# A change to a kernel

A Trainium2 kernel in raw Bass. Each change is traced through the code before it is run; then its result is given, and at the end why.

## The inputs

From the reference program:

~~~python
D_MODEL = 1024
BATCH = 1
SEQ = 256
DEPTH = 1
CHUNK = 64
MEM_LEN = 256
FOX_HEADS = 8
FOX_HEAD_DIM = 64
FOX_WIDTH = FOX_HEADS * FOX_HEAD_DIM
POOL_WIDTH = D_MODEL - FOX_WIDTH
POOL_WINDOWS = (2, 4, 8, 16)
POOL_GROUPS = len(POOL_WINDOWS)
POOL_GROUP_DIM = POOL_WIDTH // POOL_GROUPS
IN_COLS = 3 * FOX_WIDTH + POOL_WIDTH + FOX_HEADS
MEM_HEADS = 4
MEM_HEAD_DIM = 128
MEM_WIDTH = MEM_HEADS * MEM_HEAD_DIM
D_FF = ((-(-8 * D_MODEL // 3) + 255) // 256) * 256
Q_BLOCK = 128
EPS = 1e-6
DEPTH_2 = 2
N_A_LAYERS = DEPTH_2 // 2
N_B_LAYERS = DEPTH_2 - N_A_LAYERS
HEAD_DIM = 64
N_HEADS = D_MODEL // (2 * HEAD_DIM)
D_FF_2 = 2816
CONV_WIDTH = 3
NORM_EPS = 1e-6
_drawn_inputs = setup_inputs
def setup_inputs(seed=0):
    out = dict(first_inputs(seed))
    for name, value in second_inputs(seed + 1).items():
        if name != "x":
            out[name + "_2"] = value
    return out
def setup_inputs(seed=0):
    import zlib
    import numpy as np
    out = dict(_drawn_inputs(seed))
    spreads = {}
    factors = {'g_q_fox': 3.135,
     'g_k_fox': 3.151,
     'g_mem_q': 6.713,
     'g_mem_kv': 4.337,
     'g_q_mem': 6.553,
     'g_k_mem': 6.325,
     'g_ffn': 5.26,
     'kv_norm_g_2': 28.392,
     'attn_subln_g_2': 39.512,
     'norm_g_2': 6.601,
     'attn_lambda_2': 8.0}
    for name, (base, spread) in spreads.items():
        noise = np.random.default_rng([zlib.crc32(name.encode()), seed]).standard_normal(out[name].shape)
        drawn = base * np.exp(spread * noise) if base else spread * noise
        out[name] = __import__('jax').numpy.asarray(drawn.astype(out[name].dtype))
    for name, factor in factors.items():
        out[name] = (out[name] * factor).astype(out[name].dtype)
    return out
~~~

## The kernel

This version passes the check below. Parts that the changes do not touch are left out, as marked.

~~~python
import math
from contextlib import ExitStack
import numpy as np
import concourse.bass as bass
from concourse import mybir
F32 = mybir.dt.float32
F32R = mybir.dt.float32r
ALU = mybir.AluOpType
ACT = mybir.ActivationFunctionType
AX = mybir.AxisListType
P = 128
S = 256
TOKS = S // P
D = 1024
KD = D // P
HALF = 512
FOX_H, FOX_DH = 8, 64
MEM_H, MEM_DH = 4, 128
DIFF_H, DIFF_DH = 8, 64
# ... lines 20 to 24 left out
RING = 3
UNIT = 2048
U_MEMKV, U_IN, U_OUT, U_MQ, U_MO = 0, 4, 12, 16, 18
U_FFN = (20, 53, 102, 143, 184)
U_CIN, U_COUT, U_KV, U_Q, U_O = 86, 98, 135, 176, 180
# ... lines 30 to 43 left out
ST = {n: i for i, n in enumerate(["mem", "h0", "h1", "h2", "h3", "y0", "h4", "y1", "h5", "y2", "h6", "y3",
# ... lines 45 to 56 left out
def build(nc, a, out):
    lambda_init = 0.8 - 0.6 * math.exp(-0.3)
    SUB_M = 1.0 / (1.0 - lambda_init) ** 2
    slopes = [2.0 ** (-8.0 * (h + 1) / DIFF_H) for h in range(DIFF_H)]
    ctx = ExitStack()
    with ctx:
        def sb(name, shape, dt=F32):
            return ctx.enter_context(nc.sbuf_tensor(name, shape, dt))
        def sem(name):
            return ctx.enter_context(nc.semaphore(name))
# ... lines 67 to 69 left out
        xhi = sb("xt_hi", [P, KD, S], F32R)
        xlo = sb("xt_lo", [P, KD, S], F32R)
        h = sb("h", [P, TOKS, D])
        nat = sb("nat", [P, TOKS, D])
        Z = sb("Z", [P, TOKS, 4 * HALF])
        QT = sb("QT", [P, 8, S])
        KT = sb("KT", [P, 8, S])
# ... lines 77 to 79 left out
        ahi = sb("act_hi", [P, 2 * S], F32R)
        alo = sb("act_lo", [P, 2 * S], F32R)
# ... lines 82 to 86 left out
        tmp = sb("tmp", [P, TOKS, HALF])
        gpost = sb("gpost", [P, 2, D])
        gains = sb("gains", [P, 176])
        grow1 = sb("grow1", [P, P])
        grow2 = sb("grow2", [P, P])
        ident = sb("ident", [P, P])
# ... lines 93 to 99 stand in the diff
        wfhi = sb("wf_hi", [P, KD, FOX_H], F32R)
        wflo = sb("wf_lo", [P, KD, FOX_H], F32R)
        bf = sb("b_forget", [P, FOX_H])
        lamp = sb("lamp", [P, 4, DIFF_DH])
# ... lines 104 to 106 left out
        RS = sb("row_rstd", [P, len(ST), TOKS])
        HS = sb("head_squares", [P, 5, 16])
        HV = sb("head_var", [P, 5, 16])
        HR = sb("head_rstd", [P, 5, 16])
# ... lines 111 to 117 stand in the diff
        linv = sb("exp_inv", [P, 32])
        scores = [work[:, 384 * i:384 * i + 384] for i in range(4)]
        probs = [work[:, 1536 + 384 * i:1920 + 384 * i] for i in range(4)]
# ... lines 121 to 137 left out
        B = [ctx.enter_context(nc.psum_tensor(f"B{i}", [P, HALF], F32)) for i in range(6)]
        T = [ctx.enter_context(nc.psum_tensor(f"T{i}", [P, HALF], F32)) for i in range(2)]
        PAIR = [(B[0], B[1]), (B[2], B[3]), (B[4], B[5])]
        TURN = [T[0], T[1], B[4], B[5]]
        GU = PAIR[2]
        w_loaded = [sem(f"w_loaded{s}") for s in range(RING)]
        w_hi, w_lo, w_used = sem("w_hi_written"), sem("w_lo_written"), sem("w_unit_used")
        in_mem = [sem(f"mem_tok{t}_in") for t in range(TOKS)]
        in_x, in_id, in_small, in_const = sem("x_in"), sem("ident_in"), sem("small_in"), sem("const_in")
        in_gain, in_mgain = sem("gain_rows_in"), sem("memory_gain_row_in")
        gain_T, gain_ok = sem("gains_turned"), sem("gains_ready")
        post_in = [sem(f"post_gain{i}_in") for i in range(2)]
        t_done, xt_hi, xt_lo = sem("chunk_turned"), sem("xt_hi_written"), sem("xt_lo_written")
        ssq, rstd = sem("row_squares_summed"), sem("row_rstd_ready")
        h_up = sem("h_part_updated")
        tok0_done = sem("sum_tok0_half_done")
        mq_tok0 = sem("memory_queries_tok0_done")
        ev_a, ev_d = sem("group_evacuated_tok0"), sem("group_evacuated_tok1")
# ... lines 156 to 163 stand in the diff
                                                    sem("exp_done"), sem("probs_turned"), sem("probs_T_out"),
# ... lines 165 to 170 stand in the diff
                                                  sem("act_hi_written"), sem("act_lo_written"))
        conv_p, conv_t, conv_u, conv_c, conv_x = (sem("conv_product_ready"), sem("conv_turned"), sem("conv_u_out"),
                                                  sem("conv_taps_summed"), sem("conv_x_ready"))
        dve_step, act_step, pool_step = sem("dve_step"), sem("act_step"), sem("pool_step")
# ... lines 175 to 181 stand in the diff
        HN_D = 5
        @block.sync
        def _(sp):
            def load(u, slot, parts):
                if not (isinstance(u, int) and u < RING):
                    sp.wait_ge(w_lo, u - RING + 1)
                for dst, src in parts:
                    sp.dma_start(dst, src).then_inc(w_loaded[slot], 16)
            def k_unit(u, w, k0, col):
                v = w.rearrange("(k p) f -> p k f", p=P)
                r = raw[u % RING][:, :].rearrange("p (k c) -> p k c", k=4)
                load(u, u % RING, [(r[:, i:i + 2, :], v[:, k0 + i:k0 + i + 2, col:col + HALF]) for i in (0, 2)])
# ... lines 194 to 240 left out
        def _(pool):
# ... lines 242 to 253 left out
                for c in range(2):
                    pool.dma_start(grow2[r:r + 1, 64 * c:64 * c + 64], a[n]).then_inc(in_gain, 16)
            pool.dma_start(grow2[47:48, :], a["g_q_mem"]).then_inc(in_gain, 16)
# ... lines 257 to 262 stand in the diff
            with nc.allow_non_contiguous_dma(reason="8 columns of w_in"):
                pool.dma_start(wf[:, :, :], a["w_in"][0].rearrange("(k p) f -> p k f", p=P)[:, :, 2048:2056])\
                    .then_inc(in_small, 16)
            pool.dma_start(bf[:, :], a["b_forget"][0].partition_broadcast(P)).then_inc(in_small, 16)
            pool.dma_start(wpool[:, :, :], a["w_pool"][0].rearrange("g c d -> c g d")).then_inc(in_small, 16)
            pool.dma_start(lamp[:, :, :], a["attn_lambda_2"][0].partition_broadcast(P)).then_inc(in_small, 16)
            for dst, name in ((tri, "c_tri"), (foxmask, "c_mask"), (dist, "c_dist"), (sel, "c_sel"), (cnt16, "c_cnt")):
                full = (slice(None),) * len(dst.shape)
                pool.dma_start(dst[full], a[name][full]).then_inc(in_const, 16)
# ... lines 272 to 276 left out
            def windows():
                pool.wait_ge(pt_out, 2)
                pool.wait_ge(in_const, 80)
                for g, w in enumerate(WINDOWS):
                    if g == 0:
                        pool.wait_ge(pads_ok, 3)
                    src = poolT[:, g, :]
                    for level in range(g + 1):
                        d = 1 << level
                        dst = win[level % 2]
                        link(pool.tensor_tensor(dst[:, PAD:PAD + S], src[:, PAD:PAD + S], src[:, PAD - d:PAD + S - d],
                                                ALU.add))
                        src = dst
# ... lines 290 to 294 left out
            def rsqrt(dst, var, src, scale, eps, done):
                link(pool.tensor_scalar(var, src, scale, eps, ALU.mult, ALU.add))
                pool.tensor_tensor(dst, var, mhalf[:, 0:dst.shape[1]], ALU.pow).then_inc(done, 1)
            def row_stat(name, m=1.0):
                s = ST[name]
                for t in range(TOKS):
                    pool.wait_ge(ssq, 4 * s + 2 * t + 2)
                    v = SV[:, s, t:t + 1]
                    link(pool.tensor_tensor(v, SS[:, s, t, 0:1], SS[:, s, t, 1:2], ALU.add))
                    rsqrt(RS[:, s, t:t + 1], v, v, m / D, m * EPS, rstd)
            def head_stat(n, count, dh, m=1.0):
                pool.wait_ge(hn_sum, n + 1)
# ... lines 307 to 312 stand in the diff
            head_stat(1, TOKS * FOX_H, FOX_DH)
            head_stat(2, TOKS * FOX_H, FOX_DH)
            windows()
            row_stat("h1")
            for t in range(TOKS):
# ... lines 318 to 321 left out
                pool.tensor_tensor(HR[:, 3, c], HV[:, 3, c], RS[:, ST["h1"], t:t + 1].to_broadcast([P, MEM_H]),
                                   ALU.mult).then_inc(hn_r, 1)
# ... lines 324 to 327 left out
            for n, g in enumerate((2, 4)):
                pool.wait_ge(ev_a, EV_CIN + g + 1)
                pool.wait_ge(ev_d, EV_CIN + g + 1)
                pool.tensor_tensor(conv_places[g - 1], conv_places[g - 1], conv_places[g], ALU.mult).then_inc(conv_p, 1)
            row_stat("y1")
            post_gain(2, 0, 5)
# ... lines 334 to 340 stand in the diff
            for g in range(2):
                c = slice(8 * g, 8 * g + 8)
                l0 = lsum[:, 16 * g:16 * g + 16].rearrange("p (h c t) -> p c t h", c=2, t=2)[:, 0]
                pool.wait_ge(at_e, D_E + 16 * (g + 1))
                e = epsl[:, c].rearrange("p (t h) -> p t h", t=2)
                link(pool.tensor_tensor(e, l0, l0, ALU.mult))
                pool.tensor_scalar(epsl[:, c], epsl[:, c], SUB_M * EPS, 0.0, ALU.mult, ALU.add).then_inc(eps_l, 1)
# ... lines 348 to 357 left out
        def _(act):
# ... lines 359 to 367 left out
            def split_at(*units):
                for u in units:
                    if u < UNITS:
                        split(u, u % RING, u // RING)
            def turned_hi(name, gain_cols, t, k0=0, k1=KD):
                for k in range(k0, min(k1, CHUNKS[name])):
# ... lines 374 to 376 left out
                    act.activation(xhi[:, k, t * P:t * P + P], TURN[k // 2][:, (k % 2) * P:(k % 2) * P + P], ACT.Copy,
                                   scale=gains[:, g:g + 1]).then_inc(xt_hi, 1)
# ... lines 379 to 401 left out
            def evac(e, u_last, dst, pair, stat):
                act.wait_ge(w_used, u_last + 1)
                act.wait_ge(rstd, 2 * ST[stat] + 1)
                act.activation(dst, pair[0][:, :], ACT.Copy, scale=RS[:, ST[stat], 0:1]).then_inc(ev_a, 1)
            def head_square(n, src, e):
                act.wait_ge(ev_a, e + 1)
                act.wait_ge(ev_d, e + 1)
# ... lines 409 to 418 stand in the diff
            act.wait_ge(gain_ok, 2)
            turned_hi("mem", lambda k: G_MEMKV + k, 0)
            split_at(1)
            tok_squares("mem", lambda t, half: nat[:, t, half * HALF:half * HALF + HALF], 0, [(in_mem[0], 16)] * 2)
            turned_hi("mem", lambda k: G_MEMKV + k, 1)
            split_at(2)
            tok_squares("mem", lambda t, half: nat[:, t, half * HALF:half * HALF + HALF], 1, [(in_mem[1], 16)] * 2)
            split_at(3, 4)
            evac(EV_MEMKV, 1, nat[:, 0, 0:HALF], PAIR[0], "mem")
# ... lines 428 to 441 stand in the diff
            split_at(8, 9)
            evac(EV_IN + 1, 7, Z[:, 0, 512:1024], PAIR[1], "h0")
            head_square(2, Z[:, :, 512:1024], EV_IN + 1)
            act.wait_ge(f_out, 3)
            act.activation(fl[:, 2, :], fl[:, 1, :], ACT.Exp, scale=-1.0).then_inc(f_act, 1)
            act.wait_ge(f_act, 1)
            act.activation(fl[:, 3, :], fl[:, 2, :], ACT.Ln, bias=1.0).then_inc(f_act, 1)
            act.wait_ge(lam_ok, 2)
            act.activation(lam4[:, 2:4], lam4[:, 0:2], ACT.Exp).then_inc(lam_ok, 1)
            split_at(10)
            heads_out(HT_KM, memKT[:, 0:2, :], G_KM)
            split_at(11)
            evac(EV_IN + 2, 9, Z[:, 0, 1024:1536], PAIR[2], "h0")
# ... lines 455 to 460 stand in the diff
            act.wait_ge(pads_ok, 3)
            act.activation(poolT[:, 0:2, PAD:PAD + S], T[0][:, :].rearrange("p (c t) -> p c t", c=2), ACT.Copy)\
                .then_inc(pt_out, 1)
            def probs_out(r0, i, cols):
                act.wait_ge(at_r, r0 + i + 1)
# ... lines 466 to 482 stand in the diff
            for t in range(TOKS):
                act.activation(nat[:, t, HALF:D], B[t][:, :], ACT.Copy).then_inc(py_out, 1)
# ... lines 485 to 489 left out
            for t in range(TOKS):
                act.wait_ge(*((w_used, U_MQ + 2) if t else (mq_tok0, 1)))
                act.wait_ge(rstd, 2 * ST["h1"] + t + 1)
                act.wait_ge(hn_sum, 3)
                act.activation(SQ[:, t * HALF:t * HALF + HALF], PAIR[0][t][:, :], ACT.Square,
                               scale=RS[:, ST["h1"], t:t + 1]).then_inc(hn_sq, 1)
# ... lines 496 to 498 left out
            for i in range(MEM_H + 1):
                if i < MEM_H:
                    act.wait_ge(at_x, M_X + i + 1)
                    for t in range(TOKS):
                        col = 2 * i + t
# ... lines 504 to 511 left out
            def ffn(f, stat, reader, gain, squares=True):
# ... lines 513 to 515 left out
                def gate_of(j, u, pair):
# ... lines 517 to 519 left out
                    for t in range(TOKS):
                        act.activation(gate[:, t, :], pair[t][:, 0:256], ACT.Silu,
                                       scale=RS[:, ST[stat], t:t + 1]).then_inc(gate_ok, 1)
# ... lines 523 to 546 left out
            def conv_u_out(p):
# ... lines 548 to 554 left out
                for k in (2 * p, 2 * p + 1):
                    ins = act.activation(convx[:, k, :], u[:, k % 2, :], ACT.Copy,
                                         scale=gains[:, G_CONV + 16 + k:G_CONV + 17 + k])
# ... lines 558 to 594 left out
            sum_squares("y3", "q", U_FFN[3] + 32)
            turned("q", lambda k: n2(1, 2) + k, U_Q, lambda t: h_squares("h7", "q", t))
            split_at(U_Q + 3)
            evac(EV_Q, U_Q + 1, Z[:, 0, 0:HALF], PAIR[0], "h7")
# ... lines 599 to 606 stand in the diff
            for i in range(DIFF_H + 1):
                if i < DIFF_H:
# ... lines 609 to 615 stand in the diff
                    o_squares(0, 0)
                    o_squares(0, 1)
# ... lines 618 to 628 left out
        def _(dve):
# ... lines 630 to 638 left out
            def split_at(*units):
                for u in units:
                    if u < UNITS:
                        split(u, u % RING)
# ... lines 643 to 662 left out
            def evac(e, u_last, dst, pair, stat):
                dve.wait_ge(w_used, u_last + 1)
                dve.wait_ge(rstd, 2 * ST[stat] + 2)
                dve.tensor_scalar(dst, pair[1][:, :], RS[:, ST[stat], 1:2], None, ALU.mult).then_inc(ev_d, 1)
# ... lines 667 to 670 left out
            def head_scale(n, x, heads, dh):
                dve.wait_ge(hn_r, n + 1)
                v = x.rearrange("p t (h d) -> p t h d", d=dh)
                for t in range(TOKS):
                    r = HR[:, n, t * heads:(t + 1) * heads].unsqueeze(2).to_broadcast([P, heads, dh])
                    dve.tensor_tensor(v[:, t], v[:, t], r, ALU.mult).then_inc(hn_x, 1)
# ... lines 677 to 686 stand in the diff
                    dve.wait_ge(*((w_used, u_last + 1) if t else (tok0_done, 2 * H_UP[reader] + half + 1)))
                    part = h[:, t, half * HALF:half * HALF + HALF]
                    dve.tensor_tensor(part, part, PAIR[half][t][:, :], ALU.add).then_inc(h_up, 1)
            def post_update(b, stat, reader, t):
# ... lines 691 to 694 left out
                for half in range(2):
                    c = slice(half * HALF, half * HALF + HALF)
                    dve.wait_ge(ssq, 4 * ST[stat] + 2 * t + half + 1)
# ... lines 698 to 709 left out
            dve.tensor_copy(gains[:, G_MEMKV:G_MEMKV + 8], T[0][:, 0:8]).then_inc(gain_ok, 1)
# ... lines 711 to 716 left out
            dve.tensor_copy(gains[:, 0:G_ROWS1], T[0][:, 0:G_ROWS1]).then_inc(gain_ok, 1)
            dve.tensor_copy(gains[:, G_ROWS1 + 8:G_ROWS1 + G_ROWS2], T[0][:, 136:128 + G_ROWS2]).then_inc(gain_ok, 1)
            dve.wait_ge(gain_ok, 4)
            for g, dh in ((G_QF, FOX_DH), (G_QM, MEM_DH)):
                dve.tensor_scalar(gains[:, g:g + 1], gains[:, g:g + 1], dh ** -0.5, None, ALU.mult).then_inc(gain_ok, 1)
            dve.wait_ge(gain_ok, 6)
# ... lines 723 to 754 stand in the diff
            split_at(10)
            heads_out(HT_KM, memKT[:, 2:4, :], G_KM)
            split_at(11)
            evac(EV_IN + 2, 9, Z[:, 1, 1024:1536], PAIR[2], "h0")
            heads_out(HT_QF, QT[:, 2:4, :], G_QF)
            split_at(12)
# ... lines 761 to 775 stand in the diff
            for i in range(FOX_H):
                dve.wait_ge(at_s, i + 1)
                if i >= 4:
                    dve.wait_ge(at_e, 2 * (i - 3))
                for t, c0, c1 in ((0, 0, 128), (1, 128, 384)):
                    dve.scalar_tensor_tensor(out=scores[i % 4][:, c0:c1], in0=B[i % 4][:, c0:c1],
# ... lines 782 to 788 stand in the diff
                dve.wait_ge(at_v, v0 + heads)
                r = linv[:, 0:count].rearrange("p (h t) -> p t h", t=2)
                for t in range(TOKS):
                    dve.tensor_tensor(nat[:, t, 0:HALF].rearrange("p (h d) -> p h d", d=dh),
                                      B[4 + t][:, :].rearrange("p (h d) -> p h d", d=dh),
                                      r[:, t].unsqueeze(2).to_broadcast([P, heads, dh]), ALU.mult).then_inc(at_o, 1)
# ... lines 795 to 906 left out
            for g in range(4):
# ... lines 908 to 912 left out
                evac(EV_KV + g, U_KV + 2 * g + 1, kv_places[g][:, 1, :], PAIR[KV_PAIR[g]], "h6")
            ffn(3, "h6", "ffn3", n2(1, 0))
            turned("q", lambda k: n2(1, 2) + k, U_Q, lambda t: post_update(3, "y3", "q", t))
            split_at(U_Q + 3)
# ... lines 917 to 924 stand in the diff
                dve.wait_ge(at_e, D_E + 4 * i + 4)
                link(dve.reciprocal(linv[:, l1], lsum[:, l1]))
                link(dve.scalar_tensor_tensor(out=linv[:, l0], in0=lsum[:, l0], scalar=lam4[:, 0:1], in1=linv[:, l1],
                                              op0=ALU.mult, op1=ALU.mult))
                for t, c0, c1 in ((0, 0, 128), (1, 128, 384)):
                    dve.scalar_tensor_tensor(out=p0[:, c0:c1], in0=p1[:, c0:c1],
                                             scalar=linv[:, 4 * i + t:4 * i + t + 1], in1=p0[:, c0:c1],
                                             op0=ALU.mult, op1=ALU.add).then_inc(at_a, 1)
            def o_sum(g, t):
# ... lines 934 to 938 left out
                dve.scalar_tensor_tensor(out=HV[:, 4, c], in0=HS[:, 4, c], scalar=SUB_M / (2 * DIFF_DH),
                                         in1=epsl[:, c], op0=ALU.mult, op1=ALU.add).then_inc(hn_sum, 1)
            def o_norm(g, t):
                c = slice(8 * g + 4 * t, 8 * g + 4 * t + 4)
                dve.wait_ge(hn_r, HN_D + 2 * g + t + 1)
# ... lines 944 to 964 stand in the diff
                if i == 6:
                    o_norm(0, 0)
# ... lines 967 to 980 left out
        def _(pe):
# ... lines 982 to 989 left out
            def product(bank, s, c, k, t, first, last):
                x = slice(t * P, t * P + P)
                pe.matmul(bank[:, :], xlo[:, k, x], whi[s][:, c], start=first, stop=False)
                pe.matmul(bank[:, :], xhi[:, k, x], wlo[s][:, c], start=False, stop=False)
                return pe.matmul(bank[:, :], xhi[:, k, x], whi[s][:, c], start=False, stop=last)
            def columns(k):
                return slice(k % 4 * HALF, k % 4 * HALF + HALF)
            def k_unit(u, banks, k0):
                pe.wait_ge(w_lo, u + 1)
                for k in range(k0, k0 + 4):
                    for t in range(TOKS):
                        ins = product(banks[t], u % RING, columns(k), k, t, k == 0, k == KD - 1)
                ins.then_inc(w_used, 1)
            def group(u, banks):
                k_unit(u, banks, 0)
                k_unit(u + 1, banks, 4)
            def first_group(u, name, banks, src, waits, halves=False, tok0=None):
                for j in range(2 if halves else 4):
                    turn(name, 0, j, src, waits)
                for t in range(TOKS):
                    for k in range(KD):
# ... lines 1011 to 1021 left out
                        if t == 0 and k in (5, 7):
                            turn(name, 1, k - 5, src, waits)
                            turn(name, 1, k - 4, src, waits)
            def last_group(u, banks):
                for t in range(TOKS):
                    for k in range(KD):
                        if t == 0 and k % 4 == 0:
                            pe.wait_ge(w_lo, u + k // 4 + 1)
                        ins = product(banks[t], (u + k // 4) % RING, columns(k), k, t, k == 0, k == KD - 1)
                        if t and k % 4 == 3:
                            ins.then_inc(w_used, 1)
                        if t == 0 and k in (0, KD - 1):
                            ins.then_inc(tok0_done, 1)
            def h_waits(reader):
                return lambda t, half: [(h_up, h_ready(reader, t, half))]
# ... lines 1037 to 1049 stand in the diff
                pe.wait_ge(ht_d, n + 1)
            pe.wait_ge(in_id, 16)
            pe.wait_ge(in_mgain, 16)
            pe.transpose(T[0][:, 0:8], grow2[0:8, :], ident[0:8, 0:8]).then_inc(gain_T, 1)
# ... lines 1054 to 1058 left out
            pe.transpose(T[0][:, 128:128 + G_ROWS2], grow2[0:G_ROWS2, :], ident[0:G_ROWS2, 0:G_ROWS2])\
                .then_inc(gain_T, 1)
            k_unit(U_MEMKV + 3, PAIR[1], 4)
# ... lines 1062 to 1078 stand in the diff
            heads_turn(HT_KM, nat)
            k_unit(U_IN + 5, PAIR[2], 4)
            t_free_heads(HT_KM)
            pe.wait_ge(hn_x, 4)
            heads_turn(HT_QF, Z[:, :, 0:512])
            evacuated(EV_IN)
            k_unit(U_IN + 6, PAIR[0], 0)
# ... lines 1086 to 1100 stand in the diff
            evacuated(EV_IN + 2)
            for b in range(2):
                for c in range(2):
                    for t in range(TOKS):
                        col = 1024 + (2 * b + c) * P
# ... lines 1106 to 1116 left out
            def fox_scores(i):
                c, r = i // 2, slice(64 * (i % 2), 64 * (i % 2) + 64)
                if i >= 4:
                    pe.wait_ge(at_m, 2 * (i - 3))
# ... lines 1121 to 1133 stand in the diff
            fox_scores(2)
            for i in range(FOX_H):
                pe.wait_ge(at_e, 2 * i + 2)
# ... lines 1137 to 1202 left out
            def ffn(f, reader, waits):
# ... lines 1204 to 1211 left out
                def down(slot, t, half, first=False, last=False):
                    hi, lo = (last_hi, last_lo) if last else (ahi, alo)
# ... lines 1214 to 1264 left out
            def conv_feed(p, is_b):
                if not is_b:
                    pe.wait_ge(conv_p, p // 2 + 1)
                    src = Z[:, :, 512:1024] if p < 2 else Z[:, :, 1536:2048]
                    if p >= 2:
                        pe.wait_ge(conv_x, p - 1)
                else:
                    evacuated(EV_CIN + (0 if p < 2 else 5))
                    src = Z[:, :, 0:512] if p < 2 else nat[:, :, 512:1024]
# ... lines 1274 to 1320 left out
            heads_turn(HT_KD + 1, Z[:, :, 512:1024])
            k_unit(U_KV + 7, PAIR[KV_PAIR[3]], 4)
            t_free_heads(HT_KD + 1)
# ... lines 1324 to 1362 stand in the diff
            first_group(U_O, "ao", PAIR[0], nat, lambda t, half: [(at_o, 4 + 2 * (half + 1) if half == 0 else 7 + t)],
                        halves=True)
# ... lines 1365 to 1370 left out
def constants():
    p, t = np.arange(P), np.arange(S)
    ones = np.float32(1.0)
    tri = np.stack([(j * P + p[:, None] <= t[None, :]) for j in range(TOKS)], axis=1).astype(np.float32)
# ... lines 1375 to 1383 stand in the diff
        "c_tri": tri,
        "c_mask": np.where(gap >= 0, 0.0, NEG).astype(np.float32),
        "c_dist": np.where(gap >= 0, -gap, NEG).astype(np.float32),
# ... lines 1387 to 1402 left out
~~~

## The check

Each version is built for the chip and then run in the instruction-level simulator with its race detector on. The run must end, and the outputs must be finite and agree with the reference within bounds. A version can fail by a data race, a semaphore race, a deadlock, NaN or inf, wrong values, a read of memory that it has not written, or a refusal by the build. The simulator fills memory that was never written with NaN and refuses most reads of bytes that still belong to an earlier tile.

## Change 1, to the kernel above

~~~diff
--- before.py
+++ after.py
@@ -93,7 +93,11 @@
         tri = sb("tri", [P, TOKS, S])
         foxmask = sb("foxmask", [P, 384])
         dist = sb("dist", [P, 384])
-        sel = tmp[0:FOX_H, :, :].rearrange("p t (h c) -> p (t h) c", c=P)
+        distr = sb("dist_rounded", [P, 384], F32R)
+        CK = 64 + FOX_H
+        sel = tmp[0:CK, :, :].rearrange("p t (h c) -> p (t h) c", c=P)
+        selr = [t[0:CK, :].rearrange("p (h c) -> p h c", c=P) for t in (ahi, alo)]
+        slopeI = [t[:, :].rearrange("p (h c) -> p h c", c=P) for t in (ahi, alo)]
         cnt16 = sb("cnt16", [P, 4, 16])
         wpool = sb("wpool", [P, 4, P])
         wf = sb("wf", [P, KD, FOX_H])
@@ -111,7 +115,9 @@
         mhalf = sb("minus_half", [P, 16])
         fl = sb("forget", [P, 4, 16])
         cn = sb("cum_nat", [P, TOKS, FOX_H])
-        cT = sb("cum_T", [FOX_H, S])
+        fT = sb("forget_T", [FOX_H, S])
+        logf = sb("log_f", [P, TOKS, CK])
+        cT = sb("cum_T", [CK, S], F32R)
         nmax = sb("neg_max", [P, 32])
         lsum = sb("exp_sum", [P, 32])
         epsl = sb("eps_sum2", [P, 16])
@@ -156,8 +162,9 @@
         hn_sq, hn_sum, hn_r, hn_x = sem("head_squared"), sem("head_summed"), sem("head_rstd"), sem("head_normed")
         ht, ht_a, ht_d = sem("heads_turned"), sem("heads_T_bank0_out"), sem("heads_T_bank1_out")
         wf_hi_s, wf_lo_s = sem("wf_hi_written"), sem("wf_lo_written")
-        f_done, f_out, f_act, f_log = sem("f_product"), sem("f_logit_out"), sem("f_exp_ln"), sem("f_log_ready")
-        c_done, c_out = sem("cumsum_done"), sem("cumsum_out")
+        f_done, f_raw, f_out, f_act, f_log = sem("f_product"), sem("f_product_out"), sem("f_logit_out"), sem("f_exp_ln"), sem("f_log_ready")
+        c_done, c_out, c_hi = sem("cumsum_done"), sem("cumsum_out"), sem("cumsum_hi_written")
+        logf_0, sel_ok = sem("log_f_zeroed"), sem("selectors_ready")
         pt_done, pt_out = sem("pool_turned"), sem("pool_T_out")
         mixed_ok, py_done, py_out = sem("pool_mixed"), sem("pool_product"), sem("pool_out")
         at_s, at_m, at_x, at_e, at_r, at_c, at_v = (sem("scores_done"), sem("scores_masked"), sem("row_max_ready"),
@@ -165,6 +172,7 @@
                                                     sem("values_done"))
         at_o, at_a = sem("attention_out"), sem("diff_probs_ready")
         pads_ok = sem("pool_pads_zero")
+        alibi_ok = sem("alibi_ready")
         eps_l = sem("eps_sum2_ready")
         lam_ok = sem("lambda_ready")
         gate_ok, act_ok, act_t, act_hi, act_lo = (sem("gate_ready"), sem("act_ready"), sem("act_turned"),
@@ -175,7 +183,7 @@
         out_done = sem("out_written")
         block = ctx.enter_context(nc.Block())
         M_S, M_X, M_E, M_R = FOX_H, 2 * FOX_H, 2 * FOX_H, FOX_H
-        D_S, D_M, D_X, D_E, D_R = M_S + MEM_H, 2 * FOX_H, M_X + MEM_H, M_E + 2 * MEM_H, M_R + MEM_H
+        D_S, D_X, D_E, D_R = M_S + MEM_H, M_X + MEM_H, M_E + 2 * MEM_H, M_R + MEM_H
         HT_KM, HT_QF, HT_KF, HT_QM, HT_KD, HT_QD = 0, 1, 2, 3, 4, 6
         FEED_U, FEED_B = (1, 2, 5, 6), (3, 4, 7, 8)
         EV_MEMKV, EV_IN, EV_CIN, EV_KV, EV_Q = 0, 2, 6, 12, 16
@@ -257,6 +265,7 @@
             pool.dma_start(grow2[48:49, :], a["g_k_mem"]).then_inc(in_gain, 16)
             pool.dma_start(grow1[0:96, :], a["norm_g_2"].rearrange("l i (k c) -> (l i k) c", c=P)).then_inc(in_gain, 16)
             pool.dma_start(grow1[96:120, :], a["conv_k_2"].rearrange("l w (k c) -> (l w k) c", c=P)).then_inc(in_gain, 16)
+            pool.memset(logf[:, :, :], 0.0).then_inc(logf_0, 1)
             pool.memset(mhalf[:, :], -0.5).then_inc(pool_step, 1)
             steps[0] += 1
             pool.wait_ge(pool_step, steps[0])
@@ -307,6 +316,9 @@
                 rsqrt(HR[:, n, 0:count], HV[:, n, 0:count], HS[:, n, 0:count], m / dh, m * EPS, hn_r)
             post_gain(0, 0, 1)
             post_gain(1, 0, 3)
+            pool.wait_ge(in_const, 80)
+            for g in range(2):
+                pool.tensor_copy(selr[g], sel[:, 4 * g:4 * g + 4, :]).then_inc(sel_ok, 1)
             row_stat("mem")
             head_stat(0, TOKS * MEM_H, MEM_DH)
             row_stat("h0")
@@ -334,7 +346,12 @@
             row_stat("h5")
             row_stat("y2", 4.0)
             post_gain(3, 1, 1)
+            pool.tensor_copy(distr[:, :], dist[:, :]).then_inc(alibi_ok, 1)
             row_stat("h6")
+            pool.wait_ge(w_used, U_FFN[3] + 32)
+            for i in range(DIFF_H):
+                pool.tensor_scalar(slopeI[i // 4][:, i % 4, :], ident[:, :], slopes[i], 0.0, ALU.mult, ALU.add)\
+                    .then_inc(alibi_ok, 1)
             row_stat("y3", 4.0)
             post_gain(4, 1, 3)
             row_stat("h7")
@@ -409,10 +426,10 @@
                 if n:
                     act.wait_ge(hn_sum, n)
                 act.activation(SQ[:, :].rearrange("p (t c) -> p t c", t=2), src, ACT.Square).then_inc(hn_sq, 1)
-            def heads_out(n, dst, gain_col=None, scale=1.0):
+            def heads_out(n, dst, gain_col=None, scale=1.0, bank=T[0]):
                 act.wait_ge(ht, 2 * n + 1)
                 g = scale if gain_col is None else gains[:, gain_col:gain_col + 1]
-                act.activation(dst, T[0][:, :].rearrange("p (c t) -> p c t", c=2), ACT.Copy, scale=g)\
+                act.activation(dst, bank[:, :].rearrange("p (c t) -> p c t", c=2), ACT.Copy, scale=g)\
                     .then_inc(ht_a, 1)
             split_at(0)
             act.dma_start(h[:, :, :], a["x"][0].rearrange("(t p) d -> p t d", p=P)).then_inc(in_x, 16)
@@ -428,14 +445,16 @@
             head_square(0, nat[:, :, 0:HALF], EV_MEMKV)
             split_at(5)
             act.wait_ge(gain_ok, 6)
+            act.wait_ge(in_small, 64)
+            act.activation(wfhi[:, :, :], wf[:, :, :], ACT.Copy).then_inc(wf_hi_s, 1)
             turned_hi("x", lambda k: G_MIX + k, 0)
             h_squares("h0", "x", 0)
             evac(EV_MEMKV + 1, 3, memV[:, 0, :], PAIR[1], "mem")
             turned_hi("x", lambda k: G_MIX + k, 1)
             split_at(6)
             h_squares("h0", "x", 1)
-            act.wait_ge(in_small, 64)
-            act.activation(wfhi[:, :, :], wf[:, :, :], ACT.Copy).then_inc(wf_hi_s, 1)
+            act.wait_ge(f_done, 1)
+            act.activation(fT[:, :], T[0][0:FOX_H, 0:S], ACT.Copy).then_inc(f_raw, 1)
             split_at(7)
             evac(EV_IN, 5, Z[:, 0, 0:512], PAIR[0], "h0")
             head_square(1, Z[:, :, 0:512], EV_IN)
@@ -455,6 +474,8 @@
             heads_out(HT_QF, QT[:, 0:2, :], G_QF)
             split_at(12)
             heads_out(HT_KF, KT[:, 0:2, :], G_KF)
+            act.wait_ge(c_done, 1)
+            act.activation(cT[:, :], B[3][0:CK, 0:S], ACT.Copy).then_inc(c_hi, 1)
             split_at(13)
             evac(EV_IN + 3, 11, Z[:, 0, 1536:2048], PAIR[0], "h0")
             act.wait_ge(pt_done, 1)
@@ -466,17 +487,17 @@
                 if i >= 2:
                     act.wait_ge(at_v, r0 + i - 1)
                 act.activation(pT[i % 2][:, 0:cols], T[i % 2][:, 0:cols], ACT.Copy).then_inc(at_c, 1)
-            def causal_exp(x0, col0, i):
+            def causal_exp(x0, i, src):
                 act.wait_ge(at_x, x0 + 2 * i + 2)
                 for t, c0, c1 in ((0, 0, 128), (1, 128, 384)):
-                    col = col0 + 2 * i + t
-                    act.activation(probs[i % 4][:, c0:c1], scores[i % 4][:, c0:c1], ACT.Exp,
+                    col = 2 * i + t
+                    act.activation(probs[i % 4][:, c0:c1], src[:, c0:c1], ACT.Exp,
                                    bias=nmax[:, col:col + 1], accum_out=lsum[:, col:col + 1]).then_inc(at_e, 1)
             for i in range(FOX_H + 1):
                 if i < FOX_H:
                     if i >= 4:
                         act.wait_ge(at_r, i - 3)
-                    causal_exp(0, 0, i)
+                    causal_exp(0, i, scores[i % 4])
                 if i:
                     probs_out(0, i - 1, 384)
             act.wait_ge(py_done, 1)
@@ -599,8 +620,6 @@
             split_at(U_Q + 4)
             heads_out(HT_QD, QT[:, 0:2, :], scale=DIFF_DH ** -0.5)
             split_at(U_Q + 5)
-            evac(EV_Q + 1, U_Q + 3, Z[:, 0, HALF:D], PAIR[1], "h7")
-            heads_out(HT_QD + 1, QT[:, 4:6, :], scale=DIFF_DH ** -0.5)
             def o_squares(g, t):
                 act.wait_ge(at_v, D_R + 4 * g + 4)
                 act.activation(osq[:, t, g * HALF:g * HALF + HALF], PAIR[g][t][:, :], ACT.Square).then_inc(hn_sq, 1)
@@ -609,7 +628,11 @@
                     for m in (2 * i, 2 * i + 1):
                         if m >= 4:
                             act.wait_ge(at_r, D_R + i - 1)
-                        causal_exp(D_X, 0, m)
+                        causal_exp(D_X, m, B[4 + m % 2])
+                if i == 2:
+                    evac(EV_Q + 1, U_Q + 3, Z[:, 0, HALF:D], PAIR[1], "h7")
+                if i == 3:
+                    heads_out(HT_QD + 1, QT[:, 4:6, :], scale=DIFF_DH ** -0.5, bank=B[2])
                 if i:
                     probs_out(D_R, i - 1, 384)
                 if i == 5:
@@ -677,10 +700,10 @@
             def head_norm(n, x, heads, dh):
                 head_sum(n, heads, dh)
                 head_scale(n, x, heads, dh)
-            def heads_out(n, dst, gain_col=None, scale=1.0):
+            def heads_out(n, dst, gain_col=None, scale=1.0, bank=T[1]):
                 dve.wait_ge(ht, 2 * n + 2)
                 g = scale if gain_col is None else gains[:, gain_col:gain_col + 1]
-                dve.tensor_scalar(dst, T[1][:, :].rearrange("p (c t) -> p c t", c=2), g, None, ALU.mult)\
+                dve.tensor_scalar(dst, bank[:, :].rearrange("p (c t) -> p c t", c=2), g, None, ALU.mult)\
                     .then_inc(ht_d, 1)
             def h_update(reader, u_last, t):
                 for half in range(2):
@@ -723,32 +746,35 @@
             head_sum(0, MEM_H, MEM_DH)
             split_at(5)
             turned_lo("x", lambda k: G_MIX + k, 0)
+            dve.wait_ge(wf_hi_s, 1)
+            dve.tensor_tensor(wflo[:, :, :], wf[:, :, :], wfhi[:, :, :].bitcast(F32), ALU.subtract).then_inc(wf_lo_s, 1)
             head_scale(0, nat[:, :, 0:HALF], MEM_H, MEM_DH)
             evac(EV_MEMKV + 1, 3, memV[:, 1, :], PAIR[1], "mem")
             turned_lo("x", lambda k: G_MIX + k, 1)
             split_at(6)
-            dve.wait_ge(wf_hi_s, 1)
-            dve.tensor_tensor(wflo[:, :, :], wf[:, :, :], wfhi[:, :, :].bitcast(F32), ALU.subtract).then_inc(wf_lo_s, 1)
             for i in range(2):
                 link(dve.tensor_tensor(work[:, 64 * i:64 * i + DIFF_DH], lamp[:, 2 * i, :], lamp[:, 2 * i + 1, :], ALU.mult))
                 dve.reduce_sum(lam4[:, i:i + 1], work[:, 64 * i:64 * i + DIFF_DH], AX.X).then_inc(lam_ok, 1)
             split_at(7)
             evac(EV_IN, 5, Z[:, 1, 0:512], PAIR[0], "h0")
             head_norm(1, Z[:, :, 0:512], FOX_H, FOX_DH)
+            dve.wait_ge(f_done, 2)
+            f2 = fl[:, 0, :].rearrange("p (t c) -> p t c", t=2)
+            for t in range(TOKS):
+                dve.scalar_tensor_tensor(out=f2[:, t, :], in0=T[1][:, 8 * t:8 * t + 8], scalar=RS[:, ST["h0"], t:t + 1],
+                                         in1=bf[:, :], op0=ALU.mult, op1=ALU.add).then_inc(f_out, 1)
             split_at(8, 9)
             evac(EV_IN + 1, 7, Z[:, 1, 512:1024], PAIR[1], "h0")
             head_norm(2, Z[:, :, 512:1024], FOX_H, FOX_DH)
-            dve.wait_ge(f_done, 1)
-            f2 = fl[:, 0, :].rearrange("p (t c) -> p t c", t=2)
-            for t in range(TOKS):
-                dve.scalar_tensor_tensor(out=f2[:, t, :], in0=T[0][:, 8 * t:8 * t + 8], scalar=RS[:, ST["h0"], t:t + 1],
-                                         in1=bf[:, :], op0=ALU.mult, op1=ALU.add).then_inc(f_out, 1)
             dve.wait_ge(f_out, 2)
             dve.scalar_tensor_tensor(out=fl[:, 1, :], in0=fl[:, 0, :], scalar=-1.0, in1=fl[:, 0, :], op0=ALU.mult,
                                      op1=ALU.max).then_inc(f_out, 1)
             dve.wait_ge(f_act, 2)
-            dve.scalar_tensor_tensor(out=fl[:, 0, :], in0=fl[:, 0, :], scalar=0.0, in1=fl[:, 3, :], op0=ALU.min,
-                                     op1=ALU.subtract).then_inc(f_log, 1)
+            dve.wait_ge(logf_0, 1)
+            for c in (0, 64):
+                dve.scalar_tensor_tensor(out=logf[:, :, c:c + FOX_H], in0=f2, scalar=0.0,
+                                         in1=fl[:, 3, :].rearrange("p (t c) -> p t c", t=2), op0=ALU.min,
+                                         op1=ALU.subtract).then_inc(f_log, 1)
             dve.wait_ge(lam_ok, 3)
             dve.scalar_tensor_tensor(out=lam4[:, 0:1], in0=lam4[:, 3:4], scalar=-lambda_init, in1=lam4[:, 2:3],
                                      op0=ALU.add, op1=ALU.subtract).then_inc(lam_ok, 1)
@@ -761,15 +787,17 @@
             heads_out(HT_KF, KT[:, 2:4, :], G_KF)
             dve.wait_ge(c_done, 1)
             dve.tensor_copy(cn[:, :, :], B[2][:, 0:16].rearrange("p (t c) -> p t c", t=2)).then_inc(c_out, 1)
-            dve.tensor_copy(cT[:, :], B[3][0:FOX_H, 0:S]).then_inc(c_out, 1)
+            dve.wait_ge(c_hi, 1)
+            low = slice(64, CK)
+            dve.tensor_tensor(cT[low, :], B[3][low, 0:S], cT[low, :].bitcast(F32), ALU.subtract).then_inc(c_out, 1)
             split_at(13)
             evac(EV_IN + 3, 11, Z[:, 1, 1536:2048], PAIR[0], "h0")
             dve.wait_ge(pt_done, 2)
             dve.tensor_copy(poolT[:, 2:4, PAD:PAD + S], T[1][:, :].rearrange("p (c t) -> p c t", c=2)).then_inc(pt_out, 1)
-            def row_max(i, col0):
+            def row_max(i, src):
                 for t, c0, c1 in ((0, 0, 128), (1, 128, 384)):
-                    col = col0 + 2 * i + t
-                    dve.tensor_reduce(nmax[:, col:col + 1], scores[i % 4][:, c0:c1], AX.X, ALU.max, negate=True)\
+                    col = 2 * i + t
+                    dve.tensor_reduce(nmax[:, col:col + 1], src[:, c0:c1], AX.X, ALU.max, negate=True)\
                         .then_inc(at_x, 1)
             dve.wait_ge(in_const, 80)
             dve.wait_ge(c_out, 2)
@@ -782,7 +810,7 @@
                                              scalar=cn[:, t, i:i + 1], in1=foxmask[:, c0:c1], op0=ALU.add,
                                              op1=ALU.add).then_inc(at_m, 1)
                 dve.wait_ge(at_m, 2 * i + 2)
-                row_max(i, 0)
+                row_max(i, scores[i % 4])
             def values_out(e0, count, v0, heads, dh):
                 dve.wait_ge(at_e, e0 + count)
                 link(dve.reciprocal(linv[:, 0:count], lsum[:, 0:count]))
@@ -917,8 +945,6 @@
             evac(EV_Q, U_Q + 1, Z[:, 1, 0:HALF], PAIR[0], "h7")
             split_at(U_Q + 4)
             heads_out(HT_QD, QT[:, 2:4, :], scale=DIFF_DH ** -0.5)
-            split_at(U_Q + 5)
-            evac(EV_Q + 1, U_Q + 3, Z[:, 1, HALF:D], PAIR[1], "h7")
             def combine(i):
                 p0, p1 = probs[2 * i % 4], probs[(2 * i + 1) % 4]
                 l0, l1 = slice(4 * i, 4 * i + 2), slice(4 * i + 2, 4 * i + 4)
@@ -944,21 +970,21 @@
                 r = HR[:, 4, c].unsqueeze(2).to_broadcast([P, 4, 128])
                 dve.tensor_tensor(nat[:, t, g * HALF:g * HALF + HALF].rearrange("p (h d) -> p h d", d=128),
                                   PAIR[g][t][:, :].rearrange("p (h d) -> p h d", d=128), r, ALU.mult).then_inc(at_o, 1)
-            for i in range(DIFF_H + 1):
-                if i < DIFF_H:
-                    for m in (2 * i, 2 * i + 1):
-                        dve.wait_ge(at_s, D_S + m + 1)
-                        if m >= 4:
-                            dve.wait_ge(at_e, D_E + 2 * (m - 3))
-                        dve.scalar_tensor_tensor(out=scores[m % 4], in0=dist[:, :], scalar=slopes[i],
-                                                 in1=B[4 + m % 2][:, 0:384], op0=ALU.mult, op1=ALU.add)\
-                            .then_inc(at_m, 1)
-                        dve.wait_ge(at_m, D_M + m + 1)
-                        row_max(m, 0)
-                        if m == 1:
-                            heads_out(HT_QD + 1, QT[:, 6:8, :], scale=DIFF_DH ** -0.5)
-                if i:
-                    combine(i - 1)
+            def diff_max(m):
+                if m < 2 * DIFF_H:
+                    dve.wait_ge(at_s, D_S + m + 1)
+                    row_max(m, B[4 + m % 2])
+            diff_max(0)
+            diff_max(1)
+            split_at(U_Q + 5)
+            for i in range(DIFF_H):
+                diff_max(2 * i + 2)
+                combine(i)
+                diff_max(2 * i + 3)
+                if i == 1:
+                    evac(EV_Q + 1, U_Q + 3, Z[:, 1, HALF:D], PAIR[1], "h7")
+                if i == 2:
+                    heads_out(HT_QD + 1, QT[:, 6:8, :], scale=DIFF_DH ** -0.5, bank=B[3])
                 if i == 5:
                     o_sum(0, 0)
                     o_sum(0, 1)
@@ -1037,13 +1063,13 @@
             def evacuated(e):
                 pe.wait_ge(ev_a, e + 1)
                 pe.wait_ge(ev_d, e + 1)
-            def heads_turn(n, src):
+            def heads_turn(n, src, banks=T):
                 for b in range(2):
                     for c in range(2):
                         for t in range(TOKS):
                             col = (2 * b + c) * P
-                            ins = pe.transpose(T[b][:, (2 * c + t) * P:(2 * c + t) * P + P], src[:, t, col:col + P],
-                                               ident[:, :])
+                            ins = pe.transpose(banks[b][:, (2 * c + t) * P:(2 * c + t) * P + P],
+                                               src[:, t, col:col + P], ident[:, :])
                     ins.then_inc(ht, 1)
             def t_free_heads(n):
                 pe.wait_ge(ht_a, n + 1)
@@ -1062,17 +1088,20 @@
             pe.wait_ge(gain_ok, 4)
             evacuated(EV_MEMKV)
             first_group(U_IN, "x", PAIR[0], h, lambda t, half: [(in_x, 16)])
+            pe.wait_ge(wf_lo_s, 1)
+            f = T[0][0:FOX_H, 0:S]
+            for k in range(KD):
+                pe.matmul(f, wfhi[:, k, :], xlo[:, k, :], start=k == 0, stop=False)
+                pe.matmul(f, wflo[:, k, :], xhi[:, k, :], start=False, stop=False)
+                ins = pe.matmul(f, wfhi[:, k, :], xhi[:, k, :], start=False, stop=k == KD - 1)
+            ins.then_inc(f_done, 1)
             evacuated(EV_MEMKV + 1)
-            group(U_IN + 2, PAIR[1])
-            pe.wait_ge(wf_lo_s, 1)
+            k_unit(U_IN + 2, PAIR[1], 0)
+            pe.wait_ge(f_raw, 1)
             for t in range(TOKS):
-                x = slice(t * P, t * P + P)
-                for k in range(KD):
-                    o = T[0][:, 8 * t:8 * t + 8]
-                    pe.matmul(o, xlo[:, k, x], wfhi[:, k, :], start=k == 0, stop=False)
-                    pe.matmul(o, xhi[:, k, x], wflo[:, k, :], start=False, stop=False)
-                    ins = pe.matmul(o, xhi[:, k, x], wfhi[:, k, :], start=False, stop=k == KD - 1)
+                ins = pe.transpose(T[1][:, 8 * t:8 * t + 8], fT[:, t * P:t * P + P], ident[0:FOX_H, 0:FOX_H])
             ins.then_inc(f_done, 1)
+            k_unit(U_IN + 3, PAIR[1], 4)
             k_unit(U_IN + 4, PAIR[2], 0)
             pe.wait_ge(f_out, 2)
             pe.wait_ge(hn_x, 2)
@@ -1086,15 +1115,15 @@
             t_free_heads(HT_QF)
             pe.wait_ge(hn_x, 6)
             heads_turn(HT_KF, Z[:, :, 512:1024])
-            pe.wait_ge(f_log, 1)
+            pe.wait_ge(f_log, 2)
             pe.wait_ge(in_const, 80)
             evacuated(EV_IN + 1)
             for t in range(TOKS):
                 for j in range(t + 1):
-                    pe.matmul(B[2][:, 8 * t:8 * t + 8], tri[:, j, t * P:t * P + P], fl[:, 0, 8 * j:8 * j + 8],
+                    pe.matmul(B[2][:, 8 * t:8 * t + 8], tri[:, j, t * P:t * P + P], logf[:, j, 0:FOX_H],
                               start=j == 0, stop=j == t)
             for j in range(TOKS):
-                ins = pe.matmul(B[3][0:FOX_H, 0:S], fl[:, 0, 8 * j:8 * j + 8], tri[:, j, :], start=j == 0, stop=j == 1)
+                ins = pe.matmul(B[3][0:CK, 0:S], logf[:, j, :], tri[:, j, :], start=j == 0, stop=j == 1)
             ins.then_inc(c_done, 1)
             k_unit(U_IN + 7, PAIR[0], 4)
             t_free_heads(HT_KF)
@@ -1121,13 +1150,14 @@
                 b = B[i % 4]
                 for q, lo, width in ((0, 0, P), (1, P, S)):
                     pe.matmul(b[:, lo:lo + width], QT[r, c, q * P:q * P + P], KT[r, c, 0:width], start=True, stop=False)
-                    ins = pe.matmul(b[:, lo:lo + width], sel[:, i, :], cT[:, 0:width], start=False, stop=True)
+                    ins = pe.matmul(b[:, lo:lo + width], selr[i // 4][:, i % 4, :], cT[:, 0:width], start=False, stop=True)
                 ins.then_inc(at_s, 1)
             def fox_values(i):
                 pe.wait_ge(at_c, i + 1)
                 d = slice(64 * i, 64 * i + 64)
                 causal_values(i, B[4][:, d], B[5][:, d], Z[:, :, 1536 + 64 * i:1600 + 64 * i])
             pe.wait_ge(c_out, 2)
+            pe.wait_ge(sel_ok, 2)
             evacuated(EV_IN + 3)
             fox_scores(0)
             fox_scores(1)
@@ -1324,39 +1354,56 @@
             evacuated(EV_KV + 2)
             ffn(3, "ffn3", lambda t, half: [])
             first_group(U_Q, "q", PAIR[0], h, h_waits("q"))
-            k_unit(U_Q + 2, PAIR[1], 0)
-            evacuated(EV_Q)
-            heads_turn(HT_QD, Z[:, :, 0:512])
-            k_unit(U_Q + 3, PAIR[1], 4)
+            def q_chunks(*ks):
+                for k in ks:
+                    if k % 4 == 0:
+                        pe.wait_ge(w_lo, U_Q + 2 + k // 4 + 1)
+                    for t in range(TOKS):
+                        ins = product(PAIR[1][t], (U_Q + 2 + k // 4) % RING, columns(k), k, t, k == 0, k == KD - 1)
+                    if k % 4 == 3:
+                        ins.then_inc(w_used, 1)
             def diff_scores(m):
+                if m >= 2 * DIFF_H:
+                    return
                 c, r = m // 2, slice(64 * (m % 2), 64 * (m % 2) + 64)
-                if m == 0:
-                    t_free_heads(HT_QD)
                 if m >= 2:
-                    pe.wait_ge(at_m, D_M + m - 1)
+                    pe.wait_ge(at_e, D_E + 2 * m - 2)
                 b = B[4 + m % 2]
-                pe.matmul(b[:, 0:P], QT[r, c, 0:P], KT[r, c, 0:P], start=True, stop=True)
-                pe.matmul(b[:, P:3 * P], QT[r, c, P:2 * P], KT[r, c, 0:S], start=True, stop=True).then_inc(at_s, 1)
+                for q, lo, width in ((0, 0, P), (1, P, S)):
+                    pe.matmul(b[:, lo:lo + width], slopeI[c // 4][:, c % 4, :], distr[:, lo:lo + width], start=True,
+                              stop=False)
+                    ins = pe.matmul(b[:, lo:lo + width], QT[r, c, q * P:q * P + P], KT[r, c, 0:width], start=False,
+                                    stop=True)
+                ins.then_inc(at_s, 1)
             def diff_values(i):
                 pe.wait_ge(at_c, D_R + i + 1)
                 d = slice((i % 4) * P, (i % 4) * P + P)
                 causal_values(i, PAIR[i // 4][0][:, d], PAIR[i // 4][1][:, d], VD[:, :, i * P:i * P + P])
+            q_chunks(0, 1)
+            evacuated(EV_Q)
+            heads_turn(HT_QD, Z[:, :, 0:512])
+            q_chunks(2, 3)
+            t_free_heads(HT_QD)
+            pe.wait_ge(alibi_ok, DIFF_H + 1)
             diff_scores(0)
             diff_scores(1)
-            diff_scores(2)
-            evacuated(EV_Q + 1)
-            heads_turn(HT_QD + 1, Z[:, :, 512:1024])
-            diff_scores(3)
-            t_free_heads(HT_QD + 1)
+            q_chunks(4)
             for i in range(DIFF_H):
-                if i + 2 < DIFF_H:
-                    diff_scores(2 * i + 4)
+                if i == 3:
+                    t_free_heads(HT_QD + 1)
+                diff_scores(2 * i + 2)
+                diff_scores(2 * i + 3)
+                if i == 0:
+                    q_chunks(5, 6)
+                if i == 1:
+                    q_chunks(7)
                 pe.wait_ge(at_a, 2 * i + 2)
                 if i >= 2:
                     pe.wait_ge(at_c, D_R + i - 1)
                 causal_turn(i, probs[2 * i % 4], at_r)
-                if i + 2 < DIFF_H:
-                    diff_scores(2 * i + 5)
+                if i == 2:
+                    evacuated(EV_Q + 1)
+                    heads_turn(HT_QD + 1, Z[:, :, 512:1024], PAIR[1])
                 if i:
                     diff_values(i - 1)
             diff_values(DIFF_H - 1)
@@ -1375,9 +1422,9 @@
     q = np.concatenate([np.zeros(P), np.full(S, P)])
     k = np.concatenate([np.arange(P), np.arange(S)])
     gap = (q[None, :] + p[:, None] - k[None, :]).astype(np.float32)
-    sel = np.zeros((FOX_H, FOX_H, P), np.float32)
+    sel = np.zeros((64 + FOX_H, FOX_H, P), np.float32)
     for i in range(FOX_H):
-        sel[i, i, :] = -ones
+        sel[i, i, :] = sel[64 + i, i, :] = -ones
     cnt = np.stack([1.0 / np.minimum(np.arange(16) + 1, w) for w in WINDOWS]).astype(np.float32)
     return {
         "c_ident": np.eye(P, dtype=np.float32),
~~~

### Trace

1. Hunks in order.
 - Buffers: `distr`, `fT`, `logf` are new; `cT` grows to 72 partitions and becomes F32R; `sel` widens to tmp[0:72]; `selr` and `slopeI` are views of `ahi`/`alo`.
 - Semaphores: `f_raw`, `c_hi`, `logf_0`, `sel_ok`, `alibi_ok` are new; `D_M` goes.
 - Pool: memset of `logf`, two `selr` copies, `distr` copy, eight `slopeI` writes behind `w_used`.
 - ACT: `wfhi` moves earlier; `fT` copy, `cT` hi copy; `causal_exp` takes a source; the Q evacuation and turn-out move into the diff loop.
 - DVE: `wflo` moves earlier; f logits read T[1]; `logf` is written twice; `cT` low part; `row_max` takes a source; the diff loop is rebuilt.
 - PE: f product is transposed in form (T[0][0:8,0:256]) and turned into T[1]; cumsum has M=72; `q_chunks`, ALiBi matmul, HT_QD+1 into PAIR[1].
 - Constants: `c_sel` gains rows 64..71.

2. Space: `distr` 1536, `logf` 576, `fT` 1024 bytes per partition, about 3 KiB. The total cannot be formed from the printed lines, since several buffers are left out.

3. Forget product. Does T[0] still hold turned chunks when `f = T[0][0:FOX_H, 0:S]` is written? PE has just issued the token-1 products of `first_group`, which need every xhi/xlo chunk, so ACT and DVE have finished reading TURN. `start=k == 0` opens one group; operands are F32R [128,8] and [128,256], output 8 partitions by 256 columns, within one bank. ACT waits `f_done` 1, writes `fT`, increments `f_raw`. PE waits `f_raw` 1 and turns [8,128] pieces into T[1][:,8t:8t+8]; the second increment makes `f_done` 2. DVE waits 2 and reads T[1]. The next writer of T[0] and T[1] is `heads_turn(HT_KM)`, behind `f_out` 2. Closed.

4. Could ACT's `f_done` wait, standing before `split_at(7)`, close a cycle? The product needs `wf_lo_s`, which DVE raises between `turned_lo` 0 and 1; that needs `wf_hi_s`, raised by ACT before `turned_hi` 0 once `in_small` is 64 (four DMAs of 16 on the Pool queue). PE then needs unit 6: ACT's split 6 comes before its wait, and DVE's does too. Unit 7 is asked for only after `f_raw`. DVE's wait for `f_done` 2 stands before splits 8 and 9, and PE asks for unit 8 after raising it. No cycle. `lamp` and `bf` reads stay behind `wf_hi_s` and `f_done` 2 respectively, hence behind `in_small`.

5. `logf`: are columns 8..63 written? `pool.memset(logf...)` covers all 72, DVE waits `logf_0` 1 and writes 0:8 and 64:72, raising `f_log` to 2; PE waits 2. `f2` is [P,2,8], matching `fl[:,3]` rearranged. The cumsum writes B[3][0:72,0:256], with rows 8..63 zero.

6. `cT`: ACT waits `c_done` and copies all 72 rows rounded; DVE waits `c_hi`, then takes rows 64..71 as B[3] minus the rounded value. One operand is PSUM and one SBUF, which a VectorE instruction may take; both start at partition 64. DVE reads B[2] for `cn` while ACT reads B[3]: different banks. `fox_scores` waits `c_out` 2, after both B[3] readers. `sel` has -1 at rows i and 64+i and zeros elsewhere, so the product is -(hi+lo), the old term. K=72 starts at partition 0 on both operands.

7. `selr`: Pool waits `in_const` 80, reads 72 rows of tmp, writes 4*128=512 columns into each of ahi and alo. PE waits `sel_ok` 2. tmp's later DVE writers follow fox attention through PE. Whether left-out lines put another early tenant in ahi/alo is not visible; the printed users are FFN ones.

8. `slopeI` reuses ahi/alo while FFN 3 may still read them. Pool waits `w_used` 143+32=175, units 0..174. FFN 3 is units 143..175, 33 units, three for each of 11 column groups. The one unit not yet finished is 175, and `hi, lo = (last_hi, last_lo) if last else (ahi, alo)` gives the last group its own buffers. The definitions of those are left out. PE waits `alibi_ok` 9: one for `distr`, eight slopes. `ident` and `dist` arrived long before, ordered through PE's `in_id` wait and Pool's `in_const`. `row_stat("h6")` comes before the wait, so FFN 3 is not starved; 175 units do not need y3.

9. ALiBi values: slopes are powers of two, gaps at most 255, both exact under rounding. Identity times `distr` gives slope*dist; the QK matmul then adds with `start=False` on the same columns. The second range's start in that bank clears bits only, and the first range has finished its accumulation.

10. Score banks B4/B5. Map m waits `at_e` D_E+2m-2: for m=2 that is two exps of map 0; for m=15, 28, the end of map 13, the bank's last tenant. DVE's maxima precede those exps through `at_x`. DVE and ACT therefore never touch the same bank at once: ACT waits `at_x` 2m+2, and the next DVE read waits `at_s`. `nmax` columns run to 31 of 32.

11. Diff loop, first trips. PE issues scores 0 and 1, chunk 4, then at i=0 scores 2, 3, chunks 5, 6, and waits `at_a` 2. DVE does max 0, 1, split 181, max 2, combine 0 (exp 0, 1), max 3. Split 181 needs unit 178 used, which `q_chunks(2, 3)` raised before score 0. At i=1: scores 4 and 5 need exps 2 and 3; chunk 7 makes `w_used` 180; combine 1; turn 1; values 0 needs ACT's `probs_out(0)`, in ACT's i=1. ACT's i=2 evacuation waits 180, raised before PE's `at_a` 4 wait. Nothing circular.

12. Middle trip, i=2: PE scores 6 and 7, `at_a` 6, turn 2, `evacuated(EV_Q+1)`: ACT evacuates after exps 4, 5 and DVE after max 5, neither waiting on this turn. `heads_turn` into B2/B3 follows; ACT reads B[2] in its i=3 after exps 6, 7, DVE reads B[3] after max 7. PE's i=3 `t_free_heads` precedes score 8, the first user of QT[:,4]. Values 4, the next writer of PAIR[1], come at i=5. Closed.

13. Probs slots: exp m=4 waits `at_r` D_R+1, so turn 0 has read slot 0, and combine 0, which read slot 1, precedes it through `at_a`. At i=5 DVE waits for squares that ACT takes after exp 11 and `probs_out(4)`; max 11 is already issued. Last trip: max 16, 17 and scores 16, 17 return early; combine 7 feeds turn 7.

14. DVE's loop now has 8 trips instead of 9. Printed conditions use i=1, i=2, i=5 and i=6; the left-out tail is not visible, so nothing is concluded from it.

15. Weighing: no fault follows from the printed lines. The riskiest new access is Pool's write of `slopeI` over FFN operands, closed by `pool.wait_ge(w_used, U_FFN[3] + 32)` with the separate last buffers. The forecast is a pass, with hidden aliases and the space total as remaining doubt.

Verdict before the run: it passes the check (chance of passing: 80 in 100).

### Result

The version passed the check.

## Why change 1 passed

A near version failed with a data race:

~~~text
PsumBankConflict: PSUM bank conflict (core 0): PE WRITE(B1) and the earlier PE WRITE(B1) both use PSUM bank 1, partitions 0-31, and nothing orders them: the earlier instruction is PE instruction #391 and engine PE is only synchronized with PE instructions through #378. PSUM collision: two Tensor Engine matmuls from different row tiles (stationary operands at SBUF partitions 64 and 0, tiling mode 64x128) write the same PSUM bank quadrant (partitions 0-127 and 0-127) without ordering. The PE array runs different row tiles of one tiling mode concurrently; on trn2 this is NRT error 1004 (PSUM_COLLISION) at 4 or more fp32 columns per matmul and silently wrong sums at 1-2 columns.
[cut]
~~~

From that version to this one (the hunks that bear on the fault; one other is left out):

~~~diff
--- before.py
+++ after.py
@@ -95,5 +95,5 @@
         dist = sb("dist", [P, 384])
         distr = sb("dist_rounded", [P, 384], F32R)
-        CK = 32 + FOX_H
+        CK = 64 + FOX_H
         sel = tmp[0:CK, :, :].rearrange("p t (h c) -> p (t h) c", c=P)
         selr = [t[0:CK, :].rearrange("p (h c) -> p h c", c=P) for t in (ahi, alo)]
@@ -772,5 +772,5 @@
             dve.wait_ge(f_act, 2)
             dve.wait_ge(logf_0, 1)
-            for c in (0, 32):
+            for c in (0, 64):
                 dve.scalar_tensor_tensor(out=logf[:, :, c:c + FOX_H], in0=f2, scalar=0.0,
                                          in1=fl[:, 3, :].rearrange("p (t c) -> p t c", t=2), op0=ALU.min,
@@ -789,5 +789,5 @@
             dve.tensor_copy(cn[:, :, :], B[2][:, 0:16].rearrange("p (t c) -> p t c", t=2)).then_inc(c_out, 1)
             dve.wait_ge(c_hi, 1)
-            low = slice(32, CK)
+            low = slice(64, CK)
             dve.tensor_tensor(cT[low, :], B[3][low, 0:S], cT[low, :].bitcast(F32), ALU.subtract).then_inc(c_out, 1)
             split_at(13)
@@ -1420,7 +1423,7 @@
     k = np.concatenate([np.arange(P), np.arange(S)])
     gap = (q[None, :] + p[:, None] - k[None, :]).astype(np.float32)
-    sel = np.zeros((32 + FOX_H, FOX_H, P), np.float32)
+    sel = np.zeros((64 + FOX_H, FOX_H, P), np.float32)
     for i in range(FOX_H):
-        sel[i, i, :] = sel[32 + i, i, :] = -ones
+        sel[i, i, :] = sel[64 + i, i, :] = -ones
     cnt = np.stack([1.0 / np.minimum(np.arange(16) + 1, w) for w in WINDOWS]).astype(np.float32)
     return {
~~~

The riskiest place is `fox_scores(1)`. It writes B[1] first from `QT[r, c, ...]`, whose rows for odd `i` are 64 to 127, then adds the `selr` product, whose stationary operand starts at partition 0 with CK rows. What keeps it right is `CK = 64 + FOX_H`: 72 rows exceed a 64-row tile, so that matmul cannot be the second row tile of the 64-row mode.

The near version had `CK = 32 + FOX_H`, 40 rows, which fits a 64-row tile at partition 0. Its message names exactly this: PE writes to B1 from stationary operands at partitions 64 and 0, mode 64x128, unordered. The message gives an instruction number and no source line; among the printed writers of B1, the QT and `selr` matmuls of `fox_scores` for `i` = 1 and 5 are the ones that fit its start partitions and mode.

The rule comes from the message and is also in the Trainium skill's PSUM page: different row tiles of one tiling mode may not write the same bank quadrant at the same time. That issue order does not help follows from the message: the array runs such row tiles concurrently.

In the kernel before the change `sel` had 8 rows, which fits a 32-row tile; by the message's "of one tiling mode" that differs from QT's 64-row mode. The `diff_scores` lines that change 1 rewrites write B4 and B5, not B1.

On a chip. No chip run of this version is shown, and a pass in the simulator leaves that open.

The trace in hindsight. The forecast was right, but no step decided the real risk. Step 6 came nearest: "K=72 starts at partition 0 on both operands" is true, yet it never asked which PE row tile 72 rows occupy beside QT's rows 64 to 127, so the B1 question stayed unasked. Step 15 named the `slopeI` write as the riskiest access instead.

Steps 7, 8 and 14 rest partly on left-out lines (early users of `ahi`/`alo`, the `last_hi` buffers, the loop tail), and step 2 formed no space total. Step 9 tested the gaps but not the NEG entries of `dist`, whose value is not printed. The pass settles these for this build and simulator run only.

To carry over. When a change alters the contraction rows of a matmul that accumulates into a bank also written from another start partition, check that the two are not different row tiles of one tiling mode that write the same bank quadrant with nothing ordering them: here, 40 rows at partition 0 beside 64 rows at partition 64 collide, 72 rows do not.
